# Transformer layer with sparse attention, gated convolution and a 32-expert mixture

A Trainium2 kernel in raw Bass, and a series of changes to it. Each change is traced through the code, then its result is given.

PE projects the normalised input tile by tile into `ps[0]` to `ps[3]`, ACT and DVE read the tiles out, and `read_by` tells PE when a bank may be written again. Two Toeplitz matmuls into `ps[4]` and `ps[5]` give the relative-position bias, which ACT copies to `toe_sb` and stores to `dram_toe`. The experts run in a dynamic loop of `n_bodies` bodies with two pairs each; an expert has one or two blocks of 64 tokens, picked by one-hot matmuls (`gather`) and passed through up and down projections whose weights come through a ring of 12 slots. A pair's result `y_pair` is scattered into `acc` through `give_t` by `add_outputs` during the next pair, and after the loop for the last one. PE, ACT and DVE order one another only by counting semaphores, which the branches for one and two blocks step by equal amounts.

## The inputs

The reference program's inputs, by name, type and shape:

~~~text
x: float32 [1, 256, 1024]
meta_tokens: float32 [16, 1024]
rel_bias: float32 [32, 8]
norm_mix: float32 [1, 1024]
w_in: float32 [1, 1024, 5192]
b_gate: float32 [1, 2048]
w_attn_out: float32 [1, 512, 1024]
conv_w: float32 [1, 31, 512]
conv_b: float32 [1, 512]
conv_ln_g: float32 [1, 512]
conv_ln_b: float32 [1, 512]
w_conv_out: float32 [1, 512, 1024]
w_out: float32 [1, 1024, 1024]
norm_ffn: float32 [1, 1024]
w_router: float32 [1, 1024, 32]
b_router: float32 [1, 32]
w_up_gate: float32 [1, 32, 1024, 2048]
b_up_gate: float32 [1, 32, 2048]
w_down: float32 [1, 32, 1024, 1024]
b_down: float32 [1, 32, 1024]
norm_final: float32 [1024]
~~~

## The kernel

This version passes the check below. Parts that the changes do not touch are left out, as marked.

~~~python
from contextlib import ExitStack
import numpy as np
import concourse.bass as bass
from concourse import mybir
F32 = mybir.dt.float32
I32 = mybir.dt.int32
U32 = mybir.dt.uint32
ALU = mybir.AluOpType
ACT = mybir.ActivationFunctionType
AX_X = mybir.AxisListType.X
P = 128
META = 16
D = 1024
KD = D // P
SEQ = 256
QT = SEQ // P
T = META + SEQ
HEADS = 8
DH = 64
HP = HEADS // 2
TOPK = 64
IDX_SCALE = (64 ** -0.5) * (8 ** -0.5)
CH = 512
CT = CH // P
TAPS = 31
NB = 32
E = 32
FF = 1024
CAP = 64
PASS_CAP = 2 * CAP
PASSES = SEQ // PASS_CAP
PAIRS = E // 2
EPS = 1e-6
FAR = -1.0e30
TAKEN = -3.0e38
NTOE = 2 * T - 1
C_Q, C_K, C_V, C_IQ, C_IK, C_IW, C_GLU, C_GATE = 0, 512, 1024, 1536, 2048, 2112, 2120, 3144
UNIT_COLS = 256
SLOT = 2048
KEY0 = [0, META, META + P]
KEYN = [META, P, P]
SEEN = [META + P, T]
FRONT = [("in", C_GLU + CH), ("in", C_GLU), ("in", C_GLU + CH + UNIT_COLS), ("in", C_GLU + UNIT_COLS),
# ... lines 44 to 48 left out
NF = len(FRONT)
UP_UNITS, DOWN_UNITS = KD, FF // P
PAIR_UNITS = 2 * UP_UNITS + DOWN_UNITS
BODY_UNITS = 2 * PAIR_UNITS
RING = 12
assert BODY_UNITS % RING == 0
TURNS = BODY_UNITS // RING
V_MIX, V_FFN, V_CB, V_LG, V_LB, V_BG = 0, 8, 16, 20, 24, 28
V_ROWS = 44
def slot_of(u):
    return u % RING
def loads_before(u):
    return u // RING
def layer(nc, x, meta, rel_bias, norm_mix, w_in, b_gate, w_attn_out, conv_w, conv_b, ln_g, ln_b,
          w_conv_out, w_out, norm_ffn, w_router, b_router, w_ug, b_ug, w_down, b_down, norm_final,
          bucket_rows, order_rows, out):
    with ExitStack() as ctx:
        def sb(name, shape, dt=F32):
            return ctx.enter_context(nc.sbuf_tensor(name, shape, dt))
        def sem(name):
            return ctx.enter_context(nc.semaphore(name))
# ... lines 70 to 166 left out
        dram_toe = nc.dram_tensor("toeplitz_rows", (P, HEADS, NTOE), F32, kind="Internal").ap()
        ps = [ctx.enter_context(nc.psum_tensor(f"bank{i}", [P, 512], F32)) for i in range(8)]
# ... lines 169 to 282 left out
        NT = len(tiles)
        U_AO, U_CO, U_WO = 21, 23, 25
        def read_by(n):
            if n >= NT:
                return tile_dve, 4 + n - NT + 1
            dve = sum(k == "a" for k, *_ in tiles[:n + 1])
            return (tile_dve, dve) if tiles[n][0] == "a" else (tile_act, n + 1 - dve)
        CONSTS = 13 + PASSES + 1
# ... lines 291 to 347 left out
        def _(pool):
# ... lines 349 to 351 left out
            nc.gpsimd.memset(seen_bias[:], 0.0).then_inc(zeroed, 1)
            nc.gpsimd.memset(rel_sb[:], 1.0).then_inc(zeroed, 1)
            nc.gpsimd.memset(eps_col[:], EPS).then_inc(zeroed, 1)
            pool.wait_ge(zeroed, 6)
# ... lines 356 to 364 left out
            nc.gpsimd.iota(number[:], pattern=[[1, P]], base=0, channel_multiplier=0,
                           allow_small_or_imprecise_dtypes=True).then_inc(pool_done, 1)
            nc.gpsimd.memset(glu[:, :, 0:TAPS - 1], 0.0).then_inc(pool_done, 1)
            pool.wait_ge(pool_done, 7)
# ... lines 369 to 385 left out
        def _(act):
            chain = [0]
            def link(ins):
                chain[0] += 1
                ins.then_inc(act_chain, 1)
                act.wait_ge(act_chain, chain[0])
# ... lines 392 to 396 left out
            for i in (2, 0, 1):
                act.wait_ge(x_loaded[i] if i < QT else meta_loaded, 16)
                rows = x_nat[:, i, :] if i < QT else meta_nat[0:META, :]
                n = P if i < QT else META
                nc.scalar.activation(x_scaled[0:n, i, :], rows, ACT.Square,
                                     accum_out=stat[0:n, i:i + 1]).then_inc(ss_ready, 1)
            act.wait_ge(ss_ready, 3)
            nc.scalar.activation(stat[:, 3:5], stat[:, 0:2], ACT.Sqrt, scale=1.0 / D,
                                 bias=eps_col[:]).then_inc(root_ready, 1)
            nc.scalar.activation(stat[0:META, 5:6], stat[0:META, 2:3], ACT.Sqrt, scale=1.0 / D,
                                 bias=eps_col[0:META]).then_inc(root_ready, 1)
            with nc.allow_non_contiguous_dma(reason="small tables"):
                act.dma_start(rel_sb[0:NB, :], rel_bias).then_inc(rel_loaded, 16)
                act.dma_start(bucket_sb, bucket_rows).then_inc(rel_loaded, 16)
                act.dma_start(wr_sb[:], w_router.rearrange("(k p) n -> p k n", p=P)).then_inc(router_loaded, 16)
                act.dma_start(br_sb[:], b_router.rearrange("(a n) -> a n", a=1)).then_inc(router_loaded, 16)
                act.dma_start(rank_rows[:], order_rows).then_inc(router_loaded, 16)
            act.wait_ge(vec_ready, 2)
            for k in range(4):
                act.wait_ge(xt_ready, k + 1)
                nc.scalar.activation(hn[:, k, :], ps[k][:, 0:T], ACT.Copy,
                                     scale=vec[:, V_MIX + k:V_MIX + k + 1]).then_inc(hn_act, 1)
            def read_tile(n):
                kind, i, _, _ = tiles[n]
                bank = ps[n % 4]
                act.wait_ge(tile_ready, n + 1)
                if kind == "g":
                    if i >= 2:
                        act.wait_ge(tile_dve, i - 1)
                    ins = nc.scalar.activation(glu_sig[:, i % 2, :], bank[:, 0:T], ACT.Sigmoid)
                elif kind == "iq":
                    ins = nc.scalar.copy(iq[:, i, :], bank[:, 0:SEQ])
                elif kind == "ik" and i == 0:
                    act.wait_ge(pool_done, CONSTS)
                    nc.scalar.copy(ik_half[0:64, 0, :], bank[0:64, 0:T]).then_inc(idx_ready, 1)
                    ins = nc.scalar.copy(iw_t[64:72, :], bank[64:72, META:T])
                elif kind == "ik":
                    ins = nc.scalar.copy(ik_half[64:128, 1, :], bank[64:128, 0:T])
                elif kind == "q":
                    ins = nc.scalar.copy(q_t[:, i, :], bank[:, 0:SEQ])
                elif kind == "k":
                    nc.scalar.copy(k_half[0:64, 2 * i, :], bank[0:64, 0:T]).then_inc(idx_ready, 1)
                    ins = nc.scalar.copy(k_half[64:128, 2 * i + 1, :], bank[64:128, 0:T])
                elif kind == "v":
                    ins = nc.scalar.copy(v_sb[0:KEYN[i], i, :], bank[0:KEYN[i], :])
                else:
                    if i == 0:
                        act.wait_ge(hn_dve, 4)
                    ins = nc.scalar.activation(gates[:, i, :], bank[:, 0:SEQ], ACT.Sigmoid,
                                               bias=vec[:, V_BG + i:V_BG + i + 1])
                ins.then_inc(tile_act, 1)
            for n in range(first["ik"] + 2):
                if n == 4:
                    act.wait_ge(toe_ps_ready, 1)
                    link(nc.scalar.copy(toe_sb[:, 0:512], ps[4][0:HEADS, :]))
                    link(nc.scalar.copy(toe_sb[:, 512:NTOE], ps[5][0:HEADS, 0:NTOE - 512]))
                    with nc.allow_non_contiguous_dma(reason="Toeplitz rows"):
                        act.dma_start(dram_toe.rearrange("p h j -> h p j"),
                                      toe_sb.unsqueeze(1).broadcast_to([HEADS, P, NTOE])).then_inc(toe_stored, 16)
                if n == first["iq"]:
                    act.wait_ge(toe_stored, 16)
                    for i in range(QT):
                        w = SEEN[i]
                        rows = bass.AP(dram_toe.tensor, T - 1 - META - i * P,
                                       [[HEADS * NTOE - 1, P], [NTOE, HEADS], [1, w]])
                        act.dma_start(probs[i], rows).then_inc(toe_loaded, 16)
                if tiles[n][0] != "a":
                    read_tile(n)
# ... lines 465 to 475 left out
            def softmax_exp(i):
                act.wait_ge(max_ready, i + 1)
                for h in range(HEADS):
                    nc.scalar.activation(probs[i][:, h, :], probs[i][:, h, :], ACT.Exp,
                                         bias=sneg[:, i, h:h + 1],
                                         accum_out=ssum[:, i, h:h + 1]).then_inc(exp_ready, 1)
# ... lines 482 to 495 left out
            def read_gates(i0, i1):
                for n in range(first["gate"] + i0, first["gate"] + i1):
                    read_tile(n)
# ... lines 499 to 544 left out
            for signal in (sig_ready[1], actt_ready[1], givet_ready[1], y_act, y_more_act):
                act.sem_inc(signal, 1)
            def expert(g, b, e, blocks):
                n = 4 * g + (2 * b + e)
                for q in range(blocks):
                    act.wait_ge(gate_read[q], n + (1 + q))
                    act.wait_ge(act_ready[0], n + (1 + q))
                    act.wait_ge(act_ready[1], n + 1)
                    nc.scalar.activation(glu_steps[:, 1, :], glu_steps[:, 0, :], ACT.Sigmoid,
                                         scale=1.702).then_inc(sig_ready[q], 1)
                    act.wait_ge(actt_ps_ready[q], n + (1 + q))
                    nc.scalar.copy(act_t[q][:, e].rearrange("p (h j) n -> p j h n", h=2),
                                   (gate_ps, t0_ps)[q][:, :].rearrange("p (j h n) -> p j h n", j=4, h=2)
                                   ).then_inc(actt_ready[q], 1)
                    if (q, e) == (0, 1):
                        act.wait_ge(givet_ps_ready[0], 2 * g + (b + 1))
                        nc.scalar.copy(give_t, up_ps[:, 0:SEQ]).then_inc(givet_ready[0], 1)
                if blocks == 2:
                    act.wait_ge(givet_ps_ready[1], n + 2)
                    nc.scalar.copy(give_more_t[:, e], t1_ps[:, :].rearrange("p (c t) -> p c t", c=2)
                                   ).then_inc(givet_ready[1], 1)
                else:
                    for signal in (sig_ready[1], actt_ready[1], givet_ready[1]):
                        act.wait_ge(signal, n + 1)
                        act.sem_inc(signal, 1)
            with act.Fori(0, n_bodies) as g:
                for b in range(2):
# ... lines 572 to 578 left out
                    act.wait_ge(unit_used, g * BODY_UNITS + (NF + (b + 1) * PAIR_UNITS))
                    nc.scalar.copy(y_pair[:, 0:512], t0_ps[:, :]).then_inc(y_act, 1)
                    with act.If(two[0] > 0):
                        nc.scalar.copy(y_more[:, 0, :], gate_ps[:, :]).then_inc(y_more_act, 1)
                    with act.Else():
                        act.wait_ge(y_more_act, 2 * g + (b + 1))
# ... lines 585 to 593 left out
        def _(dve):
            chain = [0]
            def link(ins, behind=0):
                chain[0] += 1
                ins.then_inc(dve_chain, 1)
                if chain[0] > behind:
                    dve.wait_ge(dve_chain, chain[0] - behind)
            dve.wait_ge(root_ready, 2)
            for signal in (meta_loaded, *x_loaded):
                dve.wait_ge(signal, 16)
            link(nc.vector.reciprocal(stat[:, 6:8], stat[:, 3:5]))
            link(nc.vector.reciprocal(stat[0:META, 8:9], stat[0:META, 5:6]))
# ... lines 606 to 615 left out
            for k in range(4, KD):
                dve.wait_ge(xt_ready, k + 1)
                nc.vector.tensor_scalar(hn[:, k, :], ps[k][:, 0:T], vec[:, V_MIX + k:V_MIX + k + 1], None,
                                        ALU.mult).then_inc(hn_dve, 1)
            dve.wait_ge(pool_done, CONSTS)
            nc.vector.tensor_reduce(fold[:], ident[:].rearrange("p (g e) -> p e g", g=P // E), AX_X,
# ... lines 622 to 650 left out
            def convolve():
                for j in range(TAPS):
                    for c in range(CT):
                        src = glu[:, c, META + j:META + j + SEQ]
                        if j == 0:
                            ins = nc.vector.tensor_scalar(conv[:, c, :], src, cw[:, c, 0:1],
                                                          vec[:, V_CB + c:V_CB + c + 1], ALU.mult, ALU.add)
                        else:
                            ins = nc.vector.scalar_tensor_tensor(
                                out=conv[:, c, :], in0=src, scalar=cw[:, c, j:j + 1],
                                in1=conv[:, c, :], op0=ALU.mult, op1=ALU.add)
                        link(ins, behind=CT - 1)
            def softmax_logits(i):
                w = SEEN[i]
                dve.wait_ge(bias_ready, i + 1)
                for h in range(HEADS):
                    m = QT * HEADS + i * HEADS + h
                    dve.wait_ge(qk_ready, m + 1)
                    nc.vector.scalar_tensor_tensor(
                        out=probs[i][:, h, :], in0=ps[4 + m % 4][:, 0:w], scalar=DH ** -0.5,
                        in1=probs[i][:, h, :], op0=ALU.mult, op1=ALU.add).then_inc(logit_ready, 1)
                dve.wait_ge(logit_ready, HEADS * (i + 1))
                link(nc.vector.tensor_reduce(smax[:, i, :], probs[i], AX_X, ALU.max))
                nc.vector.tensor_scalar(sneg[:, i, :], smax[:, i, :], -1.0, None, ALU.mult).then_inc(max_ready, 1)
            def softmax_scale(i):
                dve.wait_ge(exp_ready, HEADS * (i + 1))
                link(nc.vector.reciprocal(srec[:, i, :], ssum[:, i, :]))
                nc.vector.tensor_tensor(probs[i], probs[i],
                                        srec[:, i, :].unsqueeze(2).broadcast_to([P, HEADS, SEEN[i]]),
                                        ALU.mult).then_inc(prob_ready, 1)
# ... lines 681 to 716 left out
            dve.wait_ge(attn_copied, 12)
            nc.vector.memset(y_pair, 0.0).then_inc(give_zeroed, 1)
            nc.vector.memset(give_t, 0.0).then_inc(give_zeroed, 1)
            for e in range(2):
                nc.vector.memset(give_more[e], 0.0).then_inc(give_zeroed, 1)
# ... lines 722 to 769 left out
            def experts_at(n):
                return [dve.value_load(order_of[0:1, bass.ds(n + e, 1)], min_val=0, max_val=E * PASSES + 1)
                        for e in range(2)]
            def one_hot(experts, q, dst, weighted, signal):
                for i in range(QT):
                    for e in range(2):
                        nc.vector.tensor_scalar(
                            dst[:, i, e * CAP:(e + 1) * CAP], number[:, q * CAP:(q + 1) * CAP],
                            place[:, i, bass.ds(experts[e], 1)],
                            weight[:, i, bass.ds(experts[e], 1)] if weighted else None,
                            ALU.is_equal, *([ALU.mult] if weighted else [])).then_inc(signal, 1)
            def plan_pick(experts, bank):
                one_hot(experts, 0, pick[0], False, pick_ready)
                for e in range(2):
                    nc.vector.tensor_copy(choose[0:E, bank, e * CAP:(e + 1) * CAP],
                                          ident[0:E, bass.ds(experts[e] % E, 1)].broadcast_to([E, CAP])
                                          ).then_inc(pick_ready, 1)
            def copy_picked(dst, q, value):
                dve.wait_ge(gather_ready[q], value)
                for j, src in enumerate((t0_ps, t1_ps)):
                    g_ffn = vec[:, V_FFN + 4 * j:V_FFN + 4 * j + 4].unsqueeze(2).broadcast_to([P, 4, P])
                    nc.vector.tensor_tensor(dst[:, 4 * j:4 * j + 4, :],
                                            src[:, :].rearrange("p (k n) -> p k n", k=4), g_ffn,
                                            ALU.mult).then_inc(picked_ready[q], 1)
            plan_pick([0, 1], 0)
            dve.wait_ge(weight_ps_ready, 1)
            link(nc.vector.tensor_copy(rank[:, 3 * E:3 * E + 1], ps[0][0:E, SEQ:SEQ + 1]))
            per_expert = ps[5][:, QT * E:(QT + 1) * E]
            dve.wait_ge(router_loaded, 48)
            link(nc.vector.scalar_tensor_tensor(out=rank[:, 0:E], in0=ps[5][0:E, QT * E:(QT + 1) * E],
                                                scalar=float(E), in1=rank_rows[:, 0:E],
                                                op0=ALU.mult, op1=ALU.add))
            link(nc.vector.scalar_tensor_tensor(out=rank[:, 3 * E + 1:3 * E + 2], in0=rank[:, 3 * E:3 * E + 1],
                                                scalar=float(E), in1=rank_rows[:, 2 * E + 1:2 * E + 2],
                                                op0=ALU.mult, op1=ALU.add))
# ... lines 805 to 821 left out
            link(nc.vector.memset(counts[:, 7:8], 0.0))
            nc.vector.memset(counts[:, 6:7], 0.0).then_inc(plan_ready, 1)
            for q in range(1, PASSES):
                link(nc.vector.tensor_scalar(place[:, :, q * E:(q + 1) * E], place[:, :, 0:E],
                                             -float(q * PASS_CAP), None, ALU.add), behind=1)
            for q in range(PASSES):
                link(nc.vector.tensor_copy(weight[:, :, q * E:(q + 1) * E], combine_w[:]), behind=1)
            link(nc.vector.memset(counts[:, 7:8], 0.0))
            dve.wait_ge(plan_ready, 1)
            for signal, n in ((pick2_ready, 1), (give2_ready, 1), (picked_ready[1], 1), (gate_read[1], 1),
                              (clipped[0], 2), (clipped[1], 2), (act_ready[0], 1), (act_ready[1], 1),
                              (y_dve, 1), (y_more_dve, 1)):
                dve.sem_inc(signal, n)
            n_bodies = dve.value_load(bodies[0:1, 0:1], min_val=PAIRS // 2,
                                      max_val=PASSES * PAIRS // 2)
            dve.wait_ge(give_zeroed, 4)
            def count_on(signal, before, n):
                dve.wait_ge(signal, before)
                dve.sem_inc(signal, n)
            def expert(g, b, e, blocks, which):
                if blocks == 2:
                    for i in range(QT):
                        for c in range(2):
                            at = c * P + c * CAP
                            expert_at = bass.ds(which, 1)
                            nc.vector.tensor_scalar(
                                give_more[e][:, i, at:at + CAP], number[:, CAP:2 * CAP],
                                place[:, i, expert_at], weight[:, i, expert_at],
                                ALU.is_equal, ALU.mult).then_inc(give2_ready, 1)
                n = 4 * g + (2 * b + e)
                for q in range(blocks):
                    dve.wait_ge(unit_used, g * BODY_UNITS + (NF + b * PAIR_UNITS + (e + 1) * UP_UNITS))
                    gate, lin = ((gate_ps, up_ps), (t0_ps, t1_ps))[q]
                    nc.vector.tensor_scalar(glu_steps[:, 0, :], gate[:, :], 7.0, None,
                                            ALU.min).then_inc(gate_read[q], 1)
                    dve.wait_ge(act_ready[0], n + (1 + q))
                    dve.wait_ge(act_ready[1], n + 1)
                    nc.vector.tensor_scalar(glu_steps[:, 2, :], lin[:, :], 7.0, -7.0, ALU.min,
                                            ALU.max).then_inc(clipped[q], 1)
                    dve.wait_ge(clipped[q], 2 * n + 3)
                    nc.vector.scalar_tensor_tensor(
                        out=glu_steps[:, 2, :], in0=glu_steps[:, 2, :], scalar=1.0, in1=glu_steps[:, 0, :],
                        op0=ALU.add, op1=ALU.mult).then_inc(clipped[q], 1)
                    dve.wait_ge(clipped[q], 2 * n + 4)
                    dve.wait_ge(sig_ready[q], n + (1 + q))
                    nc.vector.tensor_tensor(glu_steps[:, 3, :], glu_steps[:, 2, :], glu_steps[:, 1, :],
                                            ALU.mult).then_inc(act_ready[q], 1)
                if blocks == 1:
                    count_on(give2_ready, 4 * n + 1, 4)
                    count_on(gate_read[1], n + 1, 1)
                    count_on(clipped[1], 2 * n + 2, 2)
                    count_on(act_ready[1], n + 1, 1)
            with dve.Fori(0, n_bodies) as g:
                for b in range(2):
                    two = [dve.value_load(two_blocks[0:1, bass.ds(4 * g + (2 * b + e), 1)], min_val=0, max_val=1)
                           for e in range(2)]
                    now, then = experts_at(4 * g + 2 * b), experts_at(4 * g + (2 * b + 2))
                    with dve.If(two[0] + two[1] > 0):
                        one_hot(now, 1, pick[1], False, pick2_ready)
                        copy_picked(picked2, 1, 2 * g + (b + 2))
                    with dve.Else():
                        count_on(pick2_ready, 8 * g + (4 * b + 1), 4)
                        count_on(picked_ready[1], 4 * g + (2 * b + 1), 2)
                    one_hot(now, 0, give, True, pick_ready)
                    plan_pick(then, 1 - b)
                    for e in range(2):
                        with dve.If(two[e] > 0):
                            expert(g, b, e, 2, now[e])
                        with dve.Else():
                            expert(g, b, e, 1, now[e])
                        if e == 0:
                            copy_picked(picked[:, 1 - b], 0, 2 * g + (b + 2))
                    dve.wait_ge(unit_used, g * BODY_UNITS + (NF + (b + 1) * PAIR_UNITS))
                    nc.vector.tensor_copy(y_pair[:, 512:1024], t1_ps[:, :]).then_inc(y_dve, 1)
                    with dve.If(two[1] > 0):
                        nc.vector.tensor_copy(y_more[:, 1, :], up_ps[:, :]).then_inc(y_more_dve, 1)
                    with dve.Else():
                        count_on(y_more_dve, 2 * g + (b + 1), 1)
            dve.wait_ge(combined, 1)
            for i in range(QT):
                for c in range(2):
                    part = h2[:, i, c * 512:(c + 1) * 512]
                    nc.vector.tensor_tensor(part, acc[2 * i + c][:, :], part, ALU.add).then_inc(sum_ready, 1)
            dve.wait_ge(fin_root, 1)
            nc.vector.reciprocal(stat[:, 6:8], stat[:, 8:10]).then_inc(sum_ready, 1)
            dve.wait_ge(sum_ready, 5)
            dve.wait_ge(gfin_loaded, 16)
            for i in range(QT):
# ... lines 910 to 912 left out
        def _(pe):
# ... lines 914 to 921 left out
            for k in range(KD):
                if k >= 6:
                    pe.wait_ge(vec_ready, 2)
                for i, (t0, n) in enumerate(((META, P), (META + P, P), (0, META))):
                    if k == 0:
                        pe.wait_ge(scaled_ready, i + 1)
                    ins = nc.tensor.transpose(ps[k][:, t0:t0 + n], x_scaled[0:n, i, k * P:(k + 1) * P],
                                              ident[0:n, 0:n])
                ins.then_inc(xt_ready, 1)
            pe.wait_ge(hn_act, 4)
            pe.wait_ge(hn_dve, 4)
            def front_unit(u, n, kk=KD):
                pe.wait_ge(slot_loaded[slot_of(u)], 16 * (loads_before(u) + 1))
                return ring[:, slot_of(u), 0:kk * n].rearrange("p (k n) -> p k n", k=kk)
            used = [0]
            def project(n):
                kind, i, u, c = tiles[n]
                if n >= 4:
                    pe.wait_ge(*read_by(n - 4))
                bank = ps[n % 4]
                if kind == "v":
                    ws = [front_unit(u + j, UNIT_COLS) for j in range(2)]
                    for j, w in enumerate(ws):
                        for k in range(KD):
                            ins = mm(bank[0:KEYN[i], j * UNIT_COLS:(j + 1) * UNIT_COLS],
                                     hn[:, k, KEY0[i]:KEY0[i] + KEYN[i]], w[:, k, :],
                                     start=(k == 0), stop=(k == KD - 1))
# ... lines 949 to 965 left out
            for n in range(first["ik"] + 2):
                if n == 4:
                    pe.wait_ge(rel_loaded, 32)
                    mm(ps[4][0:HEADS, :], rel_sb[:], bucket_sb[:, 0:512], start=True, stop=True)
                    mm(ps[5][0:HEADS, 0:NTOE - 512], rel_sb[:], bucket_sb[:, 512:NTOE], start=True,
                       stop=True).then_inc(toe_ps_ready, 1)
                project(n)
            pe.wait_ge(tile_act, first["ik"] + 1 - 4 + 1)
# ... lines 974 to 979 left out
            for m in range(QT * HEADS):
# ... lines 981 to 983 left out
                mm(ps[4 + m % 4][:, 0:SEEN[i]], iq[:, h // 2, i * P:(i + 1) * P], ik_half[:, h % 2, 0:SEEN[i]],
                   start=True, stop=True).then_inc(qk_ready, 1)
            for n in range(first["q"], first["gate"]):
                project(n)
# ... lines 988 to 1004 left out
            for j in range(QT * HEADS):
# ... lines 1006 to 1011 left out
                mm(ps[4 + m % 4][:, 0:SEEN[i]], q_t[:, h // 2, i * P:(i + 1) * P], k_half[:, h, 0:SEEN[i]],
                   start=True, stop=True).then_inc(qk_ready, 1)
                if j % 2:
                    project(gate0 + 6 + j // 2)
# ... lines 1016 to 1042 left out
            for half, (u, src) in enumerate(((U_AO, attn), (U_CO, conv))):
# ... lines 1044 to 1048 left out
                for k in range(KD):
# ... lines 1050 to 1054 left out
                    ins.then_inc(tile_ready, 1)
                pe.wait_ge(tile_ready, NT + (half + 1) * KD)
                pe.sem_inc(unit_used, 2)
            pe.wait_ge(attn_copied, 12)
# ... lines 1059 to 1099 left out
            mm(ps[5][:, 2 * E:3 * E], ones[:], chosen[:, 0, :], start=True, stop=False)
            mm(ps[5][:, 2 * E:3 * E], ones[:], chosen[:, 1, :], start=False, stop=True).then_inc(place_ps_ready, 1)
            pe.wait_ge(weight_ready, 1)
            for i in range(QT):
# ... lines 1104 to 1107 left out
            def gather(q):
                for k in range(KD):
                    for i in range(QT):
                        ins = mm((t0_ps, t1_ps)[k // 4][:, (k % 4) * P:(k % 4 + 1) * P],
                                 h_scaled[:, i, k * P:(k + 1) * P], pick[q][:, i, :],
                                 start=(i == 0), stop=(i == QT - 1))
                ins.then_inc(gather_ready[q], 1)
# ... lines 1115 to 1119 left out
            mm(ps[4][0:1, E:2 * E], rank[:, 3 * E:3 * E + 1], rank[:, 2 * E:3 * E], start=True,
               stop=True).then_inc(order_ps_ready, 1)
            pe.wait_ge(ct_ready, 1)
            pe.wait_ge(ebias_loaded, 32)
# ... lines 1124 to 1132 left out
            def unit(g, b, j):
                u = NF + b * PAIR_UNITS + j
                pe.wait_ge(slot_loaded[slot_of(u)], g * (16 * TURNS) + 16 * (loads_before(u) + 1))
                return ring[:, slot_of(u), :]
            def count_on(signal, before):
                pe.wait_ge(signal, before)
                pe.sem_inc(signal, 1)
            def add_outputs(n):
                for i, c in [(i, c) for i in range(QT) for c in range(2)][slice(0, 3) if n == 3 else slice(3, 4)]:
                    ins = mm(acc[2 * i + c][:, :], give_t[:, i * P:(i + 1) * P],
                             y_pair[:, c * 512:(c + 1) * 512], start=False, stop=False, skip_group_check=True)
                return ins
            def expert(g, b, e, blocks):
                n = 4 * g + (2 * b + e)
                pe.wait_ge(clipped[0], 2 * n + 2)
                if e == 1 and blocks == 2:
                    pe.wait_ge(actt_ready[1], n + 1)
                    pe.wait_ge(givet_ready[1], n + 1)
                    pe.wait_ge(picked_ready[0], 4 * g + (2 * b + 4))
                outs = [(q, c, ((gate_ps, up_ps), (t0_ps, t1_ps))[q][c // 2], c % 2)
                        for q in range(blocks) for c in range(4)]
                for q, c, bank, half in outs[::-1]:
                    if e == 1 and (q, c) == (0, 1):
                        pe.wait_ge(actt_ready[0], n)
                    mm(bank[half * CAP:(half + 1) * CAP, :], choose[0:E, b, e * CAP:(e + 1) * CAP],
                       bu_sb[:, c * 512:(c + 1) * 512], start=True, stop=False)
                for k in range(UP_UNITS):
                    w = unit(g, b, e * UP_UNITS + k)
                    for q, c, bank, half in outs:
                        tokens = (picked[:, b], picked2)[q]
                        ins = mm(bank[half * CAP:(half + 1) * CAP, :], tokens[:, k, e * CAP:(e + 1) * CAP],
                                 w[:, c * 512:(c + 1) * 512], start=False, stop=(k == UP_UNITS - 1))
                    ins.then_inc(unit_used, 1)
                if e == 1:
                    add_outputs(3)
                def transpose_act(q):
                    pe.wait_ge(act_ready[q], n + 2)
                    for j in range(4):
                        ins = nc.tensor.transpose((gate_ps, t0_ps)[q][:, j * P:(j + 1) * P],
                                                  glu_steps[:, 3, j * P:(j + 1) * P], ident[:])
                    ins.then_inc(actt_ps_ready[q], 1)
                def transpose_give():
                    add_outputs(1)
                    for i in range(QT):
                        ins = nc.tensor.transpose(up_ps[:, i * P:(i + 1) * P], give[:, i, :], ident[:])
                    ins.then_inc(givet_ps_ready[0], 1)
                if blocks == 2:
                    transpose_act(0)
                    if e == 1:
                        transpose_give()
                    pe.wait_ge(clipped[1], 2 * n + 4)
                if e == 0:
                    pe.wait_ge(pick_ready, 20 * g + (6 + 10 * (b + 1)))
                    gather(0)
                if blocks == 1:
                    transpose_act(0)
                    if e == 1:
                        transpose_give()
                    count_on(actt_ps_ready[1], n + 1)
                    count_on(givet_ps_ready[1], n + 1)
                else:
                    if e == 0:
                        pe.wait_ge(picked_ready[0], 4 * g + (2 * b + 4))
                    transpose_act(1)
                    pe.wait_ge(give2_ready, 4 * n + 5)
                    for c in range(2):
                        for i in range(QT):
                            ins = nc.tensor.transpose(t1_ps[:, c * SEQ + i * P:c * SEQ + (i + 1) * P],
                                                      give_more[e][:, i, c * P:(c + 1) * P], ident[:])
                    ins.then_inc(givet_ps_ready[1], 1)
            def down(g, b, more):
                if more:
                    pe.wait_ge(givet_ready[0], 2 * g + (b + 1))
                for f in range(DOWN_UNITS):
                    if f % 2 == 0:
                        both = [unit(g, b, 2 * UP_UNITS + f + e).rearrange("p (f n) -> p f n", f=2)
                                for e in range(2)]
                    for c, bank in enumerate((t0_ps, t1_ps)):
                        for e in range(2):
                            ins = mm(bank[e * CAP:(e + 1) * CAP, :], act_t[0][:, e, f, :],
                                     both[e][:, f % 2, c * 512:(c + 1) * 512],
                                     start=(f == 0), stop=(f == DOWN_UNITS - 1))
                    for e in more:
                        bank = (gate_ps, up_ps)[e]
                        for c in range(2):
                            ins = mm(bank[c * CAP:(c + 1) * CAP, :], act_t[1][:, e, f, :],
                                     both[e][:, f % 2, c * 512:(c + 1) * 512],
                                     start=(f == 0), stop=(f == DOWN_UNITS - 1))
                    if f % 2:
                        ins.then_inc(unit_used, 2)
                if not more:
                    pe.wait_ge(givet_ready[0], 2 * g + (b + 1))
                for e in more:
                    pe.wait_ge((y_more_act, y_more_dve)[e], 2 * g + (b + 2))
                    for i in range(QT):
                        for c in range(2):
                            ins = mm(acc[2 * i + c][:, :], give_more_t[:, e, c, i * P:(i + 1) * P],
                                     y_more[:, e, :], start=False, stop=False, skip_group_check=True)
            with pe.Fori(0, n_bodies) as g:
                for b in range(2):
                    two = [pe.value_load(two_blocks[0:1, bass.ds(4 * g + (2 * b + e), 1)], min_val=0, max_val=1)
                           for e in range(2)]
                    for signal in (y_act, y_dve, y_more_act, y_more_dve):
                        pe.wait_ge(signal, 2 * g + (b + 1))
                    with pe.If(two[0] + two[1] > 0):
                        pe.wait_ge(pick2_ready, 8 * g + (4 * b + 5))
                        gather(1)
                        pe.wait_ge(picked_ready[1], 4 * g + (2 * b + 3))
                    with pe.Else():
                        count_on(gather_ready[1], 2 * g + (b + 1))
                    pe.wait_ge(picked_ready[0], 4 * g + (2 * b + 2))
                    for e in range(2):
                        with pe.If(two[e] > 0):
                            expert(g, b, e, 2)
                        with pe.Else():
                            expert(g, b, e, 1)
                    pe.wait_ge(actt_ready[0], 4 * g + (2 * b + 2))
                    pe.wait_ge(actt_ready[1], 4 * g + (2 * b + 3))
                    pe.wait_ge(givet_ready[1], 4 * g + (2 * b + 3))
                    pe.wait_ge(picked_ready[0], 4 * g + (2 * b + 4))
                    which = two[0] + 2 * two[1]
                    with pe.If(which < 2):
# ... lines 1255 to 1259 left out
                    with pe.Else():
# ... lines 1261 to 1264 left out
                        pe.nop()
            pe.wait_ge(y_act, 2 * n_bodies + 1)
            pe.wait_ge(y_dve, 2 * n_bodies + 1)
            add_outputs(3)
            add_outputs(1).then_inc(combined, 1)
def bucket_rows():
    j = np.arange(NTOE)
    dist = T - 1 - j
    n = np.maximum(dist, 0)
    exact = NB // 2
    large = exact + (np.log(np.maximum(n, 1) / exact) / np.log(128 / exact) * (NB - exact)).astype(np.int32)
    bucket = np.where(n < exact, n, np.minimum(large, NB - 1))
    rows = np.zeros((NB + 1, NTOE), np.float32)
    rows[bucket[dist >= 0], j[dist >= 0]] = 1.0
    rows[NB, dist < 0] = FAR
    return rows
# ... lines 1281 to 1296 left out
def kernel(**inputs):
# ... lines 1298 to 1306 left out
    for name in order:
        v = a[name] if name in whole else a[name][0]
        arrays["in_" + name] = v
        args.append(nc.dram_tensor("in_" + name, v.shape, F32, kind="ExternalInput").ap())
    arrays["in_bucket_rows"] = bucket_rows()
    args.append(nc.dram_tensor("in_bucket_rows", (NB + 1, NTOE), F32, kind="ExternalInput").ap())
    arrays["in_order_rows"] = order_rows()
    args.append(nc.dram_tensor("in_order_rows", (E, 2 * E + 2), F32, kind="ExternalInput").ap())
    args.append(nc.dram_tensor("out", (SEQ, D), F32, kind="ExternalOutput").ap())
# ... lines 1316 to 1319 left out
~~~

## The check

Each version is built for the chip and then run in the instruction-level simulator with its race detector on. The run must end, and the outputs must be finite and agree with the reference within bounds. A version can fail by a data race (a PSUM bank conflict among them), a semaphore race, a deadlock, NaN or inf, wrong values, a read of memory that it has not written, or a refusal by the build. The simulator fills memory that was never written with NaN and refuses most reads of bytes that still belong to an earlier tile.

## Change 1, to the kernel above

~~~diff
--- before.py
+++ after.py
@@ -792,6 +792,7 @@
                                             src[:, :].rearrange("p (k n) -> p k n", k=4), g_ffn,
                                             ALU.mult).then_inc(picked_ready[q], 1)
             plan_pick([0, 1], 0)
+            one_hot([0, 1], 1, pick[1], False, pick2_ready)
             dve.wait_ge(weight_ps_ready, 1)
             link(nc.vector.tensor_copy(rank[:, 3 * E:3 * E + 1], ps[0][0:E, SEQ:SEQ + 1]))
             per_expert = ps[5][:, QT * E:(QT + 1) * E]
@@ -828,7 +829,7 @@
                 link(nc.vector.tensor_copy(weight[:, :, q * E:(q + 1) * E], combine_w[:]), behind=1)
             link(nc.vector.memset(counts[:, 7:8], 0.0))
             dve.wait_ge(plan_ready, 1)
-            for signal, n in ((pick2_ready, 1), (give2_ready, 1), (picked_ready[1], 1), (gate_read[1], 1),
+            for signal, n in ((give2_ready, 1), (picked_ready[1], 1), (gate_read[1], 1),
                               (clipped[0], 2), (clipped[1], 2), (act_ready[0], 1), (act_ready[1], 1),
                               (y_dve, 1), (y_more_dve, 1)):
                 dve.sem_inc(signal, n)
@@ -877,19 +878,18 @@
                            for e in range(2)]
                     now, then = experts_at(4 * g + 2 * b), experts_at(4 * g + (2 * b + 2))
                     with dve.If(two[0] + two[1] > 0):
-                        one_hot(now, 1, pick[1], False, pick2_ready)
                         copy_picked(picked2, 1, 2 * g + (b + 2))
                     with dve.Else():
-                        count_on(pick2_ready, 8 * g + (4 * b + 1), 4)
                         count_on(picked_ready[1], 4 * g + (2 * b + 1), 2)
                     one_hot(now, 0, give, True, pick_ready)
                     plan_pick(then, 1 - b)
+                    one_hot(then, 1, pick[1], False, pick2_ready)
                     for e in range(2):
                         with dve.If(two[e] > 0):
                             expert(g, b, e, 2, now[e])
                         with dve.Else():
                             expert(g, b, e, 1, now[e])
-                        if e == 0:
+                        if e == 1:
                             copy_picked(picked[:, 1 - b], 0, 2 * g + (b + 2))
                     dve.wait_ge(unit_used, g * BODY_UNITS + (NF + (b + 1) * PAIR_UNITS))
                     nc.vector.tensor_copy(y_pair[:, 512:1024], t1_ps[:, :]).then_inc(y_dve, 1)
@@ -1148,14 +1148,17 @@
                 if e == 1 and blocks == 2:
                     pe.wait_ge(actt_ready[1], n + 1)
                     pe.wait_ge(givet_ready[1], n + 1)
-                    pe.wait_ge(picked_ready[0], 4 * g + (2 * b + 4))
                 outs = [(q, c, ((gate_ps, up_ps), (t0_ps, t1_ps))[q][c // 2], c % 2)
                         for q in range(blocks) for c in range(4)]
-                for q, c, bank, half in outs[::-1]:
+                for q, c, bank, half in (outs if e == 0 else outs[::-1]):
                     if e == 1 and (q, c) == (0, 1):
                         pe.wait_ge(actt_ready[0], n)
+                    if e == 0 and (q, c) == (1, 0):
+                        pe.wait_ge(picked_ready[1], 4 * g + (2 * b + 3))
                     mm(bank[half * CAP:(half + 1) * CAP, :], choose[0:E, b, e * CAP:(e + 1) * CAP],
                        bu_sb[:, c * 512:(c + 1) * 512], start=True, stop=False)
+                if e == 0 and blocks == 1:
+                    pe.wait_ge(picked_ready[1], 4 * g + (2 * b + 3))
                 for k in range(UP_UNITS):
                     w = unit(g, b, e * UP_UNITS + k)
                     for q, c, bank, half in outs:
@@ -1163,7 +1166,7 @@
                         ins = mm(bank[half * CAP:(half + 1) * CAP, :], tokens[:, k, e * CAP:(e + 1) * CAP],
                                  w[:, c * 512:(c + 1) * 512], start=False, stop=(k == UP_UNITS - 1))
                     ins.then_inc(unit_used, 1)
-                if e == 1:
+                if e == 0:
                     add_outputs(3)
                 def transpose_act(q):
                     pe.wait_ge(act_ready[q], n + 2)
@@ -1172,26 +1175,29 @@
                                                   glu_steps[:, 3, j * P:(j + 1) * P], ident[:])
                     ins.then_inc(actt_ps_ready[q], 1)
                 def transpose_give():
-                    add_outputs(1)
                     for i in range(QT):
                         ins = nc.tensor.transpose(up_ps[:, i * P:(i + 1) * P], give[:, i, :], ident[:])
                     ins.then_inc(givet_ps_ready[0], 1)
                 if blocks == 2:
                     transpose_act(0)
-                    if e == 1:
+                    if e == 0:
+                        add_outputs(1)
+                    else:
                         transpose_give()
                     pe.wait_ge(clipped[1], 2 * n + 4)
-                if e == 0:
+                if e == 1:
                     pe.wait_ge(pick_ready, 20 * g + (6 + 10 * (b + 1)))
                     gather(0)
                 if blocks == 1:
                     transpose_act(0)
-                    if e == 1:
+                    if e == 0:
+                        add_outputs(1)
+                    else:
                         transpose_give()
                     count_on(actt_ps_ready[1], n + 1)
                     count_on(givet_ps_ready[1], n + 1)
                 else:
-                    if e == 0:
+                    if e == 1:
                         pe.wait_ge(picked_ready[0], 4 * g + (2 * b + 4))
                     transpose_act(1)
                     pe.wait_ge(give2_ready, 4 * n + 5)
@@ -1235,9 +1241,8 @@
                     for signal in (y_act, y_dve, y_more_act, y_more_dve):
                         pe.wait_ge(signal, 2 * g + (b + 1))
                     with pe.If(two[0] + two[1] > 0):
-                        pe.wait_ge(pick2_ready, 8 * g + (4 * b + 5))
+                        pe.wait_ge(pick2_ready, 8 * g + (4 * b + 4))
                         gather(1)
-                        pe.wait_ge(picked_ready[1], 4 * g + (2 * b + 3))
                     with pe.Else():
                         count_on(gather_ready[1], 2 * g + (b + 1))
                     pe.wait_ge(picked_ready[0], 4 * g + (2 * b + 2))
~~~

This change builds `pick[1]` one pair ahead, moves `gather(0)` and the `copy_picked` into `picked` from the first expert to the second, and moves `add_outputs` to the first. Two things are to be checked: whether each one-hot write of `pick[1]` follows the `gather(1)` that reads its earlier contents, and whether ACT has finished reading `t0_ps` and `t1_ps` when `gather(0)` overwrites them for either value of `blocks`.

DVE writes `pick[1]` once before the loop and once per pair, with four steps of `pick2_ready` each time. PE asks for `8 * g + (4 * b + 4)`, the first four plus four per earlier pair. The next write stands after `copy_picked(picked2, 1, 2 * g + (b + 2))`, which waits on `gather_ready[1]`; in the other branch no `gather(1)` runs. Each write follows its reader.

Take a pair with `two[0]` = 1 and `two[1]` = 0. In the first expert PE runs `transpose_act(1)` into `t0_ps`, and ACT copies that to `act_t[1]`, stepping `actt_ready[1]`. In the second expert PE awaits `actt_ready[1]` only under `e == 1 and blocks == 2`, and `blocks` is 1. Apart from the `slot_loaded` waits for weights in `unit`, its other waits before `gather(0)` are `clipped[0]` and `pick_ready`, which DVE steps without needing that copy, and `actt_ready[0]` at n, which ACT steps before that copy. `transpose_act(0)`, with its `act_ready[0]` wait, stands behind `gather(0)`. So `gather(0)` writes the bank of `t0_ps` while ACT may still be reading it.

Verdict: it fails with a data race.

Result: the version failed with a data race.

~~~text
PsumBankConflict: PSUM bank conflict (core 0): PE WRITE(bank6) and the earlier Activation READ(bank6) both use PSUM bank 6, partitions 0-31, and nothing orders them: the earlier instruction is Activation instruction #156 and engine PE is only synchronized with Activation instructions through #155. Two engines may not access one 2048-byte PSUM bank within the same 32-partition quadrant at the same time, reads included and whether or not their bytes overlap (here partitions 0-127 on Activation and 0-127 on PE): the bank is one single-ported RAM per partition and the hardware does not arbitrate. On trn2 the NEFF runs to completion and NRT reports TRAINIUM_NC_ERROR_TYPE_PSUM_COLLISION (NRT_EXEC_COMPLETED_WITH_ERR, code 1004), a colliding read can return corrupted data and a colliding Activation or DVE write is mostly dropped; measured for every pairing of a PE write, an Activation read or write and a DVE read or write in one block, clean across quadrants and across banks. Order the two with a semaphore wait, or put them on different banks. (neuron-cc's scheduler fences such pairs, in a pass concourse does not run; Tile serializes the accesses to each PSUM bank.)
[cut]
~~~

## Change 2, to the kernel above

~~~diff
--- before.py
+++ after.py
@@ -897,7 +897,7 @@
                         nc.vector.tensor_copy(y_more[:, 1, :], up_ps[:, :]).then_inc(y_more_dve, 1)
                     with dve.Else():
                         count_on(y_more_dve, 2 * g + (b + 1), 1)
-            dve.wait_ge(combined, 1)
+            dve.wait_ge(combined, n_bodies * 2)
             for i in range(QT):
                 for c in range(2):
                     part = h2[:, i, c * 512:(c + 1) * 512]
@@ -928,6 +928,11 @@
                     ins = nc.tensor.transpose(ps[k][:, t0:t0 + n], x_scaled[0:n, i, k * P:(k + 1) * P],
                                               ident[0:n, 0:n])
                 ins.then_inc(xt_ready, 1)
+            pe.wait_ge(rel_loaded, 32)
+            pe.wait_ge(hn_dve, 2)
+            mm(ps[4][0:HEADS, :], rel_sb[:], bucket_sb[:, 0:512], start=True, stop=True)
+            mm(ps[5][0:HEADS, 0:NTOE - 512], rel_sb[:], bucket_sb[:, 512:NTOE], start=True,
+               stop=True).then_inc(toe_ps_ready, 1)
             pe.wait_ge(hn_act, 4)
             pe.wait_ge(hn_dve, 4)
             def front_unit(u, n, kk=KD):
~~~

This change adds the two Toeplitz matmuls to PE before the front projections, ahead of the pair at `n == 4`, and makes DVE's final wait on `combined` ask for `n_bodies * 2`. Two things are to be checked: whether the matmul pairs write `ps[4]` and `ps[5]` only when no other engine is still reading them, and whether PE's increments bring `combined` to `n_bodies * 2`.

The added pair waits for `hn_dve` at 2. DVE steps it once per k starting from 4, so its reads of `ps[4]` and `ps[5]` are over and the added matmuls write free banks. They raise `toe_ps_ready` to 1. ACT's `act.wait_ge(toe_ps_ready, 1)` is thereby met, and its copies from `ps[4]` and `ps[5]` into `toe_sb` can run before PE reaches `n == 4`. There PE waits for `rel_loaded` at 32, long met, and writes `ps[4]` again. No wait ahead of that pair can depend on the copies, since in the original kernel the copies wait for that very pair. Nothing orders PE's second write behind ACT's read of the same bank, so they can collide even though the values are equal.

`n_bodies` is at least `PAIRS // 2` = 8, so DVE asks `combined` for 16 or more. PE's `add_outputs(1).then_inc(combined, 1)` stands after its loop and steps it once. That wait could never end, but it lies at the tail; the collision in the front is met first.

Verdict: it fails with a data race.

Result: the version failed with a data race.

~~~text
PsumBankConflict: PSUM bank conflict (core 0): PE WRITE(bank4) and the earlier Activation READ(bank4) both use PSUM bank 4, partitions 0-31, and nothing orders them: the earlier instruction is Activation instruction #20 and engine PE is only synchronized with Activation instructions through #17. Two engines may not access one 2048-byte PSUM bank within the same 32-partition quadrant at the same time, reads included and whether or not their bytes overlap (here partitions 0-7 on Activation and 0-7 on PE): the bank is one single-ported RAM per partition and the hardware does not arbitrate. On trn2 the NEFF runs to completion and NRT reports TRAINIUM_NC_ERROR_TYPE_PSUM_COLLISION (NRT_EXEC_COMPLETED_WITH_ERR, code 1004), a colliding read can return corrupted data and a colliding Activation or DVE write is mostly dropped; measured for every pairing of a PE write, an Activation read or write and a DVE read or write in one block, clean across quadrants and across banks. Order the two with a semaphore wait, or put them on different banks. (neuron-cc's scheduler fences such pairs, in a pass concourse does not run; Tile serializes the accesses to each PSUM bank.)
[cut]
~~~

## Change 3, to the kernel above

~~~diff
--- before.py
+++ after.py
@@ -1201,8 +1201,6 @@
                                                       give_more[e][:, i, c * P:(c + 1) * P], ident[:])
                     ins.then_inc(givet_ps_ready[1], 1)
             def down(g, b, more):
-                if more:
-                    pe.wait_ge(givet_ready[0], 2 * g + (b + 1))
                 for f in range(DOWN_UNITS):
                     if f % 2 == 0:
                         both = [unit(g, b, 2 * UP_UNITS + f + e).rearrange("p (f n) -> p f n", f=2)
@@ -1220,8 +1218,13 @@
                                      start=(f == 0), stop=(f == DOWN_UNITS - 1))
                     if f % 2:
                         ins.then_inc(unit_used, 2)
-                if not more:
-                    pe.wait_ge(givet_ready[0], 2 * g + (b + 1))
+                pe.wait_ge(y_act, 2 * g + (b + 2))
+                pe.wait_ge(y_dve, 2 * g + (b + 2))
+                for i in range(QT):
+                    for c in range(2):
+                        ins = mm(acc[2 * i + c][:, :], give_t[:, i * P:(i + 1) * P],
+                                 y_pair[:, c * 512:(c + 1) * 512], start=False, stop=False,
+                                 skip_group_check=True)
                 for e in more:
                     pe.wait_ge((y_more_act, y_more_dve)[e], 2 * g + (b + 2))
                     for i in range(QT):
~~~

This change makes `down` add the current pair's `give_t` and `y_pair` product to `acc` after waiting on `y_act` and `y_dve`, in place of its `givet_ready[0]` waits. Two things are to be checked: whether each pair's product enters `acc` exactly once, counting the `add_outputs` calls, and whether ACT's copy of `up_ps` into `give_t` is ordered before `down` overwrites `up_ps` and reads `give_t`.

`add_outputs` multiplies `give_t` by `y_pair` into `acc` with `start=False`: three of the four (i, c) blocks in `add_outputs(3)`, the fourth in `add_outputs(1)`. Both run in the second expert of the following pair, before the transposes that refill `give_t` and before `y_pair` is rewritten, so they add the former pair. In the first pair they add the memset zeros; the calls after the loop add the last pair. That covers each pair once. The changed `down` waits for `y_act` and `y_dve` at `2 * g + (b + 2)` and issues the same four matmuls on the same buffers. Every such product enters `acc` twice.

`down` rewrites `up_ps` only when the second expert has two blocks. PE has then awaited `givet_ready[1]` at `4 * g + (2 * b + 3)`, stepped by ACT's `give_more_t` copy, which follows the `give_t` copy in a queue that the Trainium skill's PSUM page calls strict FIFO. The read of `give_t` follows `y_act`, later still. That order holds, and DVE adds an `acc` with these products doubled to `h2`.

Verdict: it gives wrong values.

Result: the version gave wrong values.

~~~text
output 0 (1, 256, 1024): relative error 2.276e-01 (under 2e-2 is asked for); farthest at (0, 68, 736): 1.7191764116287231 for -2.0201494693756104
~~~

## Change 4, to the kernel above

~~~diff
--- before.py
+++ after.py
@@ -416,6 +416,12 @@
                 act.wait_ge(xt_ready, k + 1)
                 nc.scalar.activation(hn[:, k, :], ps[k][:, 0:T], ACT.Copy,
                                      scale=vec[:, V_MIX + k:V_MIX + k + 1]).then_inc(hn_act, 1)
+            act.wait_ge(toe_ps_ready, 1)
+            link(nc.scalar.copy(toe_sb[:, 0:512], ps[4][0:HEADS, :]))
+            link(nc.scalar.copy(toe_sb[:, 512:NTOE], ps[5][0:HEADS, 0:NTOE - 512]))
+            with nc.allow_non_contiguous_dma(reason="Toeplitz rows"):
+                act.dma_start(dram_toe.rearrange("p h j -> h p j"),
+                              toe_sb.unsqueeze(1).broadcast_to([HEADS, P, NTOE])).then_inc(toe_stored, 16)
             def read_tile(n):
                 kind, i, _, _ = tiles[n]
                 bank = ps[n % 4]
@@ -446,13 +452,6 @@
                                                bias=vec[:, V_BG + i:V_BG + i + 1])
                 ins.then_inc(tile_act, 1)
             for n in range(first["ik"] + 2):
-                if n == 4:
-                    act.wait_ge(toe_ps_ready, 1)
-                    link(nc.scalar.copy(toe_sb[:, 0:512], ps[4][0:HEADS, :]))
-                    link(nc.scalar.copy(toe_sb[:, 512:NTOE], ps[5][0:HEADS, 0:NTOE - 512]))
-                    with nc.allow_non_contiguous_dma(reason="Toeplitz rows"):
-                        act.dma_start(dram_toe.rearrange("p h j -> h p j"),
-                                      toe_sb.unsqueeze(1).broadcast_to([HEADS, P, NTOE])).then_inc(toe_stored, 16)
                 if n == first["iq"]:
                     act.wait_ge(toe_stored, 16)
                     for i in range(QT):
~~~

This change moves ACT's wait on `toe_ps_ready`, its two copies into `toe_sb` and the store to `dram_toe` from `n == 4` to before the first `read_tile`. Two things are to be checked: whether PE can reach the increment of `toe_ps_ready` without ACT having read any front tile, and whether the first four tiles stay intact in `ps[0]` to `ps[3]` until their later reads.

PE's loop runs `project(0)` to `project(3)` and then, at `n == 4`, the two Toeplitz matmuls. `pe.wait_ge(*read_by(n - 4))` stands under `if n >= 4`, so the first four projections await no reader; their weights come by `slot_loaded`. Ahead of them PE needs `hn_act` and `hn_dve` at 4; ACT's four `hn_act` steps stand before the moved wait, and DVE's four do not depend on it. `rel_loaded` at 32 comes from two loads that ACT started earlier. The step of `toe_ps_ready` precedes `project(4)`, so PE reaches it while ACT stands at the moved wait.

Tile n lies in `ps[n % 4]`, while the moved copies read `ps[4]` and `ps[5]`. Tiles 4 to 7 are the next to write `ps[0]` to `ps[3]`, and each first awaits `read_by` of the tile it replaces, a count on `tile_act` or `tile_dve` that those reads raise. A later read by ACT delays those writes and loses nothing. `read_tile` calls no `link`, so the `act_chain` counts of the two copies still match their waits.

Verdict: it passes the check.

Result: the version passed the check.
